# A change to a kernel

A Trainium2 kernel in Tile. Each change is traced through the code before it is run; then its result is given, and at the end why.

## The inputs

From the reference program:

~~~python
D_MODEL = 1024
BATCH = 1
SEQ = 1024
DEPTH = 2
MIX_WIDTH = D_MODEL
GM_GROUPS = 4
GM_CH = MIX_WIDTH // 2 // GM_GROUPS
GM_CHUNK = 128
GM_WIDTH = GM_GROUPS * GM_CH
ATT_HEADS = 8
ATT_HD = MIX_WIDTH // 2 // ATT_HEADS
ATT_WIDTH = ATT_HEADS * ATT_HD
DILATED_PATTERNS = ((128, 1), (512, 4), (2048, 16))
ATT_BLOCK = 128
DIL_PAD = ATT_BLOCK * 16
IN_EVEN = 2 * GM_WIDTH + 3 * ATT_WIDTH + MIX_WIDTH
RW_HEAD = 64
RW_HEADS = D_MODEL // RW_HEAD
RW_DECAY_LORA = 64
RW_AAA_LORA = 64
RMS_EPS = 1e-6
LNX_EPS = 64e-5
N_EVEN = (DEPTH + 1) // 2
N_ODD = DEPTH // 2
kernel_name = "hybrid_gmlp_dilated_alibi_rwkv7"
_first_inputs = setup_inputs
~~~

The reference program's inputs, by name, type and shape:

~~~text
x: float32 [1, 1024, 1024]
ln_even: float32 [1, 1024]
w_in_even: float32 [1, 1024, 3584]
gm_norm: float32 [1, 4, 128]
gm_ws: float32 [1, 4, 128, 128]
gm_b: float32 [1, 4, 128]
w_out_even: float32 [1, 1024, 1024]
ln_odd: float32 [1, 1024]
rw_mu: float32 [1, 6, 1024]
rw_wr: float32 [1, 1024, 1024]
rw_wk: float32 [1, 1024, 1024]
rw_wv: float32 [1, 1024, 1024]
rw_wg: float32 [1, 1024, 1024]
rw_w0: float32 [1, 1024]
rw_w1: float32 [1, 1024, 64]
rw_w2: float32 [1, 64, 1024]
rw_a0: float32 [1, 1024]
rw_a1: float32 [1, 1024, 64]
rw_a2: float32 [1, 64, 1024]
rw_kk: float32 [1, 1024]
rw_ka: float32 [1, 1024]
rw_rk: float32 [1, 16, 64]
rw_lnw: float32 [1, 1024]
rw_lnb: float32 [1, 1024]
rw_wo: float32 [1, 1024, 1024]
final_norm: float32 [1024]
~~~

## The kernel

This version passes the check below. Parts that the changes do not touch are left out, as marked.

~~~python
import math
from contextlib import ExitStack
import concourse.bass as bass
import concourse.tile as tile
from concourse import mybir
from concourse._compat import with_exitstack
F32 = mybir.dt.float32
F32R = mybir.dt.float32r
I32 = mybir.dt.int32
AF = mybir.ActivationFunctionType
OP = mybir.AluOpType
AX = mybir.AxisListType
S = 1024
D = 1024
P = 128
KT = D // P
NB = S // P
CB = 256
GW = 512
HD = 64
NHD = 16
NC = 16
CH = 64
EPS = 1e-6
BIG = 1e30
C0 = math.exp(-0.5)
MAN = {mybir.EngineType.PE, mybir.EngineType.DVE, mybir.EngineType.Activation}
ENG = {mybir.EngineType.PE, mybir.EngineType.DVE, mybir.EngineType.Activation, mybir.EngineType.Pool}
N4 = 34
LQ = 3
SQ = 5
GELU0 = math.sqrt(2.0 / math.pi)
GELU1 = 0.044715 * GELU0
NY = 4
NA = 6
NT = 4
XD = 6
GR = 9
FT = ((("BK", 3), ("BK", 3), ("BK", 3)), (("Nt", 1), ("tm", 1), ("FX", 1)), (("UV", 3), ("UV", 3), ("UV", 3)))
N2 = 7
EVEN_PLAN = (
# ... lines 42 to 60 stand in the diff
        yield name, int(tok[len(name):])
def bc(ap, n, p=P):
    return bass.AP(tensor=ap.tensor, offset=ap.offset, ap=[[0, p], [1, n]])
class Ctx:
    def s4(self, shape, dtype, name):
        return self.p4.tile(shape, dtype, name=name, tag="s4", bufs=N4)
    def s2(self, shape, dtype, name):
        return self.p2.tile(shape, dtype, name=name, tag="s2", bufs=N2)
    def bA(self, shape, name):
        return self.ps.tile(shape, F32, name=name, tag="bA", bufs=3)
    def bB(self, shape, name):
        return self.ps.tile(shape, F32, name=name, tag="bB", bufs=1)
    def bC(self, shape, name):
        return self.ps.tile(shape, F32, name=name, tag="bC", bufs=2)
    def bD(self, shape, name):
        return self.ps.tile(shape, F32, name=name, tag="bD", bufs=1)
def split(g, raw, shape, name, sub):
    nc = g.nc
    hi, lo = g.s4(shape, F32R, name + "h"), g.s4(shape, F32R, name + "l")
    nc.scalar.activation(hi, raw, AF.Copy)
    sub.tensor_tensor(lo, raw, hi.bitcast(F32), OP.subtract)
    return hi, lo
def load_half(g, w, c0, i):
    raw = g.s4([P, 4, CB], F32, "wraw")
    g.nc.sync.dma_start(raw, w[i * 512:(i + 1) * 512, c0:c0 + CB].rearrange("(k p) c -> p k c", p=P))
    return raw
def split_wk(g, raws, sub=None):
    return [split(g, raw, [P, 4, CB], "w", sub or (g.nc.vector if i else g.nc.gpsimd)) for i, raw in enumerate(raws)]
def wk(t):
    return (lambda k: t[k // 4][0][:, k % 4, :]), (lambda k: t[k // 4][1][:, k % 4, :])
def load_wk(g, w, c0, sub=None):
    return wk(split_wk(g, [load_half(g, w, c0, i) for i in range(2)], sub))
def load_m(g, w, c0, i):
    raw = g.s4([P, KT, P], F32, "wraw")
    g.nc.sync.dma_start(raw, w[:, c0 + i * P:c0 + (i + 1) * P].rearrange("(k p) c -> p k c", p=P))
    return raw
def split_wm(g, raws, sub=None):
    return [split(g, raw, [P, KT, P], "w", sub or (g.nc.vector if i else g.nc.gpsimd)) for i, raw in enumerate(raws)]
def wm(t):
    return (lambda k, m: t[m][0][:, k, :]), (lambda k, m: t[m][1][:, k, :])
def load_wm(g, w, c0):
    return wm(split_wm(g, [load_m(g, w, c0, i) for i in range(2)]))
def mm3(nc, ps, ah, al, bh, bl):
    n = 0
    for k in range(KT):
        for a, b in ((ah, bh), (ah, bl), (al, bh)):
            nc.tensor.matmul(ps, a(k), b(k), start=(n == 0), stop=(n == 3 * KT - 1))
            n += 1
def token_major(g, x, w, evac, fs=(0, 1)):
    tokens_major(g, x, ((w, evac),), fs)
def tokens_major(g, x, parts, fs=(0, 1), ahead=lambda b, i: None):
    ps = [None] * len(parts)
    for b in range(4 * fs[0], 4 * fs[-1] + 4):
        sl = slice((b % 4) * P, (b % 4 + 1) * P)
        for i, ((wh, wl), evac) in enumerate(parts):
            if b % 2 == 0:
                ps[i] = g.bA([P, 2, CB], "pj")
            ahead(b, i)
            mm3(g.nc, ps[i][:, b % 2, :], lambda k: x[0][k // 2, b // 4][:, k % 2, sl],
                lambda k: x[1][k // 2, b // 4][:, k % 2, sl], wh, wl)
            if b % 2:
                evac(b // 2, ps[i])
def chan_major(g, x, w, evac, fs=(0, 1)):
    wh, wl = w
    for f in fs:
        for m in range(2):
            ps = g.bA([P, 512], "pj")
            mm3(g.nc, ps, lambda k: wh(k, m), lambda k: wl(k, m),
                lambda k: x[0][k // 2, f][:, k % 2, 0:512], lambda k: x[1][k // 2, f][:, k % 2, 0:512])
            evac(m, f, ps)
def rstd(g, ss, scale, eps, n):
    nc = g.nc
    v = g.sm.tile([P, n], F32, name=f"rv{n}")
    nc.vector.tensor_scalar(v, ss, scale, eps, op0=OP.mult, op1=OP.add)
    s = g.sm.tile([P, n], F32, name=f"rs{n}")
    nc.scalar.activation(s, v, AF.Sqrt)
    r = g.sm.tile([P, n], F32, name=f"rr{n}")
    nc.vector.reciprocal(r, s)
    t = g.sm.tile([P, n], F32, name=f"rt{n}")
    nc.vector.tensor_tensor(t, r, r, OP.mult)
# ... lines 141 to 161 left out
def even_layer(g, a):
# ... lines 163 to 179 left out
    def scale(b, n=1):
        for i in range(n):
            sl = slice(i * D // n, (i + 1) * D // n)
            nc.vector.scalar_tensor_tensor(xt[b][:, sl], xt[b][:, sl], rs[b], lnb[:, sl], op0=OP.mult, op1=OP.mult)
    def transposed(b, qs=(0, 1)):
        sl = slice((b % 4) * P, (b % 4 + 1) * P)
# ... lines 186 to 194 left out
    def ev_v(c):
        def f(b2, ps):
# ... lines 197 to 202 left out
            for i in range(2):
                nc.sync.dma_start(g.dv_d[2 * c + i][:, 2 * b2:2 * b2 + 2],
                                  vt[:, :, 2 * i:2 * i + 2].bitcast(F32).rearrange("p j h e d -> p j h (e d)"))
        return f
    def ev_qk(c, dram, scale):
        def fn(m, f, ps):
# ... lines 209 to 212 left out
            sl = slice(f * 512, (f + 1) * 512)
# ... lines 214 to 217 left out
    def ev_va(c):
        st["va"] = [g.s4([P, 4, CB], F32, "va") for _ in range(2)]
        def fn(b2, ps):
            v = st["va"][b2 // 2][:, 2 * (b2 % 2):2 * (b2 % 2) + 2, :]
# ... lines 222 to 287 left out
    plan = list(order(EVEN_PLAN))
# ... lines 289 to 312 left out
    with g.tc.manual_schedule(engines=MAN):
# ... lines 314 to 316 left out
        for q in range(2):
            t += split_wk(g, wr[0][q:q + 1], nc.vector)
            if q:
                st1 = stat(1)
            transposed(0, (q,))
        w0.append((wk(t), ev_v(0)))
        st1()
# ... lines 324 to 342 left out
    for kind, c in plan:
# ... lines 344 to 355 left out
        for p in list(obs):
# ... lines 357 to 359 left out
def gmlp_consts(g, a):
# ... lines 361 to 367 left out
    for gi in range(4):
        nc.gpsimd.affine_select(ws[:, gi, :], ws[:, gi, :], pattern=[[-1, P]], compare_op=OP.is_ge,
                                fill=0.0, base=0, channel_multiplier=1)
# ... lines 371 to 376 left out
def bias_tiles(g):
    nc, tc = g.nc, g.tc
    with tc.tile_pool(name="bias", bufs=1, reuse_waits="tile") as bp:
        di = bp.tile([P, S], I32, name="di")
        nc.gpsimd.iota(di, pattern=[[-1, S]], base=896, channel_multiplier=1)
# ... lines 382 to 398 left out
        ve.tensor_scalar(t, dist, 0.0, None, op0=OP.is_ge)
# ... lines 400 to 409 left out
class Attention:
# ... lines 411 to 416 left out
    def head(self, h):
# ... lines 418 to 421 left out
        rh, rl = slice(r0, r0 + HD), slice(HD - r0, P - r0)
# ... lines 423 to 488 left out
        for f in range(2):
# ... lines 490 to 493 left out
            sl = slice(f * 512, (f + 1) * 512)
            nc.vector.tensor_tensor(ob[:, sl], ob[:, sl], rb.rearrange("p j t -> p (j t)"), OP.mult)
        return ob
def even_out(g, a, hT):
# ... lines 498 to 500 left out
    with tc.tile_pool(name="e3", bufs=2, reuse_waits="tile") as pool:
# ... lines 502 to 506 left out
        for b in range(NB):
# ... lines 508 to 515 left out
            for c2 in range(2):
# ... lines 517 to 520 left out
                cs = slice(c2 * 512, (c2 + 1) * 512)
# ... lines 522 to 535 left out
def odd_params(g, a):
# ... lines 537 to 560 left out
    g.smask = g.s2([P, 8, CH], F32, "smask")
# ... lines 562 to 573 left out
def lora(g, hT, wt, TH, UA):
    nc = g.nc
    for f in range(2):
# ... lines 577 to 589 left out
        sl = slice(f * 512, (f + 1) * 512)
# ... lines 591 to 626 left out
class Prep:
# ... lines 628 to 646 left out
    def __call__(self, p, f, pk):
        g, nc, pool = self.g, self.g.nc, self.pool
        sl = slice(f * 512, (f + 1) * 512)
        kk, rk = g.pr[:, 8, p:p + 1], g.pr[:, 10, p:p + 1]
        c3 = lambda t: t.rearrange("p (c t) -> p c t", t=CH)
# ... lines 652 to 669 left out
        nc.gpsimd.tensor_copy(g.EC[:, p, f * 8:(f + 1) * 8, None], E3[:, :, CH - 1:CH])
        AR = pool.tile([P, 8, 2, CH], F32, name="AR", bufs=2)
        BK = pool.tile([P, 8, 2, CH], F32, name="BK", bufs=2)
        nc.vector.scalar_tensor_tensor(AR[:, :, 0, 1:CH], c3(ks)[:, :, 1:CH], kk, E3[:, :, 0:CH - 1],
# ... lines 674 to 695 left out
def odd_layer(g, a, hT, wt, out):
# ... lines 697 to 708 left out
    def ev_v(c):
        def fn(b2, ps):
            t = g.s2([P, 2, 2, CB // 2], F32, "rt")
            for j in range(2):
                nc.scalar.activation(t[:, j].rearrange("p e (q d) -> p e q d", d=CH),
                                     ps[:, j].rearrange("p (q e d) -> p e q d", e=2, d=CH), AF.Copy)
                nc.sync.dma_start(g.v_d[(2 * b2 + j) * P:(2 * b2 + j + 1) * P, :, c * P:(c + 1) * P], t[:, j])
# ... lines 716 to 797 left out
        g.nc.scalar.dma_start(g.sg_d[n % KT, :, f * 512:(f + 1) * 512], t)
    def pieces(self):
        for n in range(2 * KT):
            ps = self.g.bA([P, 512], "pj")
            for k in range(KT):
                self.mm(n, ps, k)
                if k == KT - 1:
                    self.finish(n, ps)
                yield
def norms(g):
    nc = g.nc
    g.rn = rn = g.consts.tile([P, NB, 32], F32, name="rn")
    for c2 in range(2):
        for e in range(2):
            for b in range(2):
                l0 = ((2 * e + b) * 2 + c2) * 8
                src = bass.AP(tensor=g.ss_d.tensor, offset=g.ss_d.offset + e * KT * S + c2 * 64 + 32 * b,
                              ap=[[S, 8], [128, NB], [1, 32]])
                nc.sync.dma_start(rn[l0:l0 + 8], src)
    nc.vector.tensor_scalar(rn[0:64], rn[0:64], 1e-24, None, op0=OP.max)
    nc.vector.reciprocal(rn[0:64], rn[0:64])
    nc.vector.tensor_copy(rn[64:128], rn[0:64])
class Rwkv:
    def __init__(self, g, pool):
        nc = g.nc
        self.g, self.pool = g, pool
        self.T = {}
        self.rings = {}
        X = self.ring("X", 0, 1, [P, 2, KT, CH])
        for e in range(2):
            nc.gpsimd.memset(X[32 + 64 * e:64 + 64 * e, :, :, 0:32], 0.0)
        self.Ws = pool.tile([P, KT, CH], F32, name="Ws")
    def ring(self, name, c, n, shape):
        k = name, c % n
        if k not in self.rings:
            self.rings[k] = self.g.s4(shape, F32, name)
        return self.rings[k]
    def load(self, c):
        g, nc = self.g, self.g.nc
        A = self.ring("A", c, NA, [P, KT, 2, CH])
        nc.sync.dma_start(A, g.A_d[:, c])
        BK = self.pool.tile([P, KT, 2, CH], F32, name="BK", bufs=3)
        nc.sync.dma_start(BK, g.BK_d[:, c])
        self.T[c] = dict(A=A, BK=BK)
    def load_uv(self, c):
        g, nc, pool = self.g, self.g.nc, self.pool
        UV = pool.tile([P, 2, KT, CH], F32, name="UV", bufs=3)
        v = g.v_d[c * CH:(c + 1) * CH]
        for e in range(2):
            r = 64 - 64 * e
            nc.sync.dma_start(UV[r:r + 64, e].rearrange("t q d -> t (q d)"), v[:, e])
        self.T[c]["UV"] = UV
    def scores(self, c, qq):
        g, nc, t = self.g, self.g.nc, self.T[c]
        A, BK = t["A"], t["BK"]
        if qq == 0:
            t["MY"] = self.ring("MY", c, NY, [P, NHD, CH])
        pm = self.pm[:, :, qq]
        for i in range(4):
            q = 4 * qq + i
            for j in range(2):
                for e in range(2):
                    r, o = slice(64 * e, 64 * e + 64), slice(64 * (e ^ j), 64 * (e ^ j) + 64)
                    nc.tensor.matmul(pm[o, e, i], BK[r, q, e ^ j], A[r, q, 1], start=True, stop=True)
        nc.scalar.activation(t["MY"].rearrange("p (e q) t -> p e q t", e=2)[:, :, 4 * qq:4 * qq + 4], pm, AF.Copy)
    def alphas(self, c):
        g, nc, t = self.g, self.g.nc, self.T[c]
        M = self.ring("M", c // 2, 2, [P, 2, KT, CH])
        t["AK"] = AK = self.ring("AK", c // 2, 3, [P, 2, KT, CH])[:, c % 2]
        pa, pk = g.bC([P, KT, CH], "pt"), g.bC([P, KT, CH], "pt")
        for q in range(KT):
            for e in range(2):
                r = slice(64 * e, 64 * e + 64)
                nc.tensor.matmul(pa[r, q], t["A"][r, q, 0], t["BK"][r, q, e], start=True, stop=True)
            for e in range(2):
                r, o = slice(64 * e, 64 * e + 64), slice(64 - 64 * e, 128 - 64 * e)
                nc.tensor.matmul(pk[o, q], t["BK"][r, q, 1 - e], t["A"][r, q, 0], start=True, stop=True)
        nc.scalar.activation(M[:, c % 2], pa, AF.Copy)
        nc.scalar.activation(AK, pk, AF.Copy)
    def store_M(self, b2):
# ... lines 878 to 884 stand in the diff
        if c < NC - 1:
            v = BK.rearrange("p q j t -> p q (j t)")
            g.nc.gpsimd.tensor_tensor(v, v, g.EC[:, :, c:c + 1].to_broadcast([P, KT, P]), OP.mult)
    def transposed(self, c):
        g, nc = self.g, self.g.nc
        if c < NC - 1:
            BK = self.T[c]["BK"]
            self.T[c]["BKT"] = BKT = self.ring("BKT", c, NT, [P, KT, P])
            for q in range(2):
                pt = g.bC([P, 4, P], "pt")
# ... lines 895 to 907 stand in the diff
        g, nc, pool = self.g, self.g.nc, self.pool
        Nf = pool.tile([P, 1056], F32, name="Nt", bufs=1)
        Nt = Nf[:, 0:1024].rearrange("p (t s) -> p t s", s=32)
        m = g.MA_d[b2]
        for par in range(2):
            nc.sync.dma_start(Nf[64 * par:64 * par + 64, 0:1024], m.rearrange("k c q t s -> (k c q) (t s)"))
        self.T[2 * b2]["Nt"] = Nf, Nt
    def inverse_p(self, b2):
        g, nc, pool = self.g, self.g.nc, self.pool
        Xf = pool.tile([P, 544], F32, name="xm", bufs=1)
        nc.gpsimd.memset(Xf, 0.0)
        DN = pool.tile([P, 2, 4, 8, 8], F32, name="DN", bufs=1)
        D, Nd = DN[:, 0], DN[:, 1]
        nc.gpsimd.memset(D, 0.0)
        nc.gpsimd.tensor_copy(D.rearrange("p k c t -> p k (c t)")[:, :, 0:64:9],
                              g.rn[:, b2].rearrange("p (k t) -> p k t", t=8))
        self.blank = Xf, D, Nd
    def inverse_a(self, b2):
        g, nc, pool = self.g, self.g.nc, self.pool
        Nf, Nt = self.T[2 * b2]["Nt"]
        Xf, D, Nd = self.blank
        X = Xf[:, 0:512].rearrange("p (c t) -> p c t", t=32)
        r = g.rn[:, b2].rearrange("p (k t) -> p k t", t=8)
        nc.vector.tensor_tensor(Nd, Nf.rearrange("p (k z) -> p k z", z=264)[:, :, 0:256]
                                .rearrange("p k (t s) -> p k t s", s=32)[:, :, :, 0:8],
                                r[:, :, :, None].to_broadcast([P, 4, 8, 8]), OP.mult)
        self.T[2 * b2]["inv"] = Nt, X, D, Nd, Xf
        self.diag(D, Nd, 1, 5)
    def diag(self, D, Nd, t0, t1):
        nc = self.g.nc
        for t in range(t0, t1):
            tv = self.tmp()[:, :4 * t * t].rearrange("p (k c s) -> p k c s", k=4, c=t)
            nc.vector.tensor_tensor(tv, D[:, :, 0:t, 0:t], Nd[:, :, t, 0:t][:, :, None, :].to_broadcast([P, 4, t, t]),
                                    OP.mult)
            nc.vector.tensor_reduce(D[:, :, 0:t, t], tv, AX.X, OP.add)
    def inverse_d(self, b2):
        nc = self.g.nc
        Nt, X, D, Nd, Xf = self.T[2 * b2]["inv"]
        self.diag(D, Nd, 5, 8)
        Xd = Xf.rearrange("p (k z) -> p k z", z=136)[:, :, 0:128].rearrange("p k (c t) -> p k c t", t=32)
        for par in range(2):
            h = slice(64 * par, 64 * par + 64)
            nc.vector.tensor_copy(Xd[h, :, :, 0:8], D[h, :, par:8:2])
        nc.vector.tensor_copy(Nd, D.rearrange("p k c t -> p k t c"))
        self.rows = (s for i in range(1, 4) for s in self.inverse_b(b2, i))
    def inverse_b(self, b2, i):
        g, nc = self.g, self.g.nc
        Nt, X, _, D = self.T[2 * b2]["inv"][:4]
        n, k = 4 * i, 8 * i
        R = g.sm.tile([P, 12, 8], F32, name="R", bufs=1)
        step = 1024 // (n * k)
        for r0 in range(0, 8, step):
            r1 = min(8, r0 + step)
            sh = [P, r1 - r0, n, k]
            tv = self.tmp()[:, :(r1 - r0) * n * k].rearrange("p (r c s) -> p r c s", c=n, s=k)
            nc.vector.tensor_tensor(tv, Nt[:, k + r0:k + r1, 0:k][:, :, None].to_broadcast(sh),
                                    X[:, 0:n, 0:k][:, None].to_broadcast(sh), OP.mult)
            nc.vector.tensor_reduce(R.rearrange("p c r -> p r c")[:, r0:r1, 0:n], tv, AX.X, OP.add)
            yield
        tv = self.tmp()[:, :8 * n * 8].rearrange("p (c t s) -> p c t s", t=8, s=8)
        nc.vector.tensor_tensor(tv, D[:, i][:, None].to_broadcast([P, n, 8, 8]),
                                R[:, 0:n][:, :, None].to_broadcast([P, n, 8, 8]), OP.mult)
        nc.vector.tensor_reduce(X[:, 0:n, k:k + 8], tv, AX.X, OP.add)
        yield
    def inverse_c(self, b2):
        X, xd = self.T[2 * b2]["inv"][1], self.g.XT_d[b2]
        for par in range(2):
            self.g.nc.sync.dma_start(xd[:, :, :, :, par].rearrange("k c q a t -> (k c q) a t"),
                                     X[64 * par:64 * par + 64])
    def load_X(self, b2):
        X, xd = self.ring("X", b2, 1, None), self.g.XT_d[b2]
        for k in range(4):
            b = k % 2
            self.g.nc.sync.dma_start(X[32 * k:32 * k + 32, :, :, 32 * b:32 * b + 32].rearrange("p c q t -> p (c q) t"),
                                     xd[k].rearrange("c q a e t -> (a e) (c q) t"))
    def merge_x(self, b2):
        nc, X = self.g.nc, self.ring("X", b2, 1, None)
        self.T[2 * b2]["mg"] = mg = self.pool.tile([P, 2, KT, 32], F32, name="rt", bufs=2)
        nc.vector.transpose(mg.rearrange("p c q t -> p (c q) t"), X.rearrange("p c q t -> p (c q) t")[:, :, 0:32])
    def merge_a(self, b2):
        g, nc = self.g, self.g.nc
        X, M = self.ring("X", b2, 1, None), self.ring("M", b2, 2, None)
        pt = g.bC([P, 2, KT, 32], "pt")
        self.T[2 * b2]["mh"] = mh = self.pool.tile([P, 2, KT, 32], F32, name="rt", bufs=2)
        for c in range(2):
            for q in range(KT):
                for e in range(2):
                    r, o = slice(64 * e + 32, 64 * e + 64), slice(64 * e, 64 * e + 32)
                    nc.tensor.matmul(pt[o, c, q], M[r, c, q, 0:32], X[r, c, q, 32:64], start=True, stop=True)
        for e in range(2):
            o = slice(64 * e, 64 * e + 32)
            nc.scalar.activation(mh[o], pt[o], AF.Copy)
    def merge_b(self, b2):
        g, nc = self.g, self.g.nc
        X, mg, mh = self.ring("X", b2, 1, None), self.T[2 * b2]["mg"], self.T[2 * b2]["mh"]
        pt = g.bC([P, 2, KT, 32], "pt")
        for c in range(2):
            for q in range(KT):
                for e in range(2):
                    o = slice(64 * e, 64 * e + 32)
                    nc.tensor.matmul(pt[o, c, q], mg[o, c, q], mh[o, c, q], start=True, stop=True)
        for e in range(2):
            o = slice(64 * e, 64 * e + 32)
            nc.scalar.activation(X[o, :, :, 32:64], pt[o], AF.Copy)
    def Wkeys(self, c):
        g, nc, t = self.g, self.g.nc, self.T[c]
        self.pw = pw = g.bA([P, KT, CH], "ch")
        for q in range(KT):
            for e in range(2):
                o, r = slice(64 * e, 64 * e + 64), slice(64 - 64 * e, 128 - 64 * e)
                nc.tensor.matmul(pw[o, q], t["AK"][r, q], t["UV"][r, e, q], start=q == 0, stop=False)
            yield
    def W(self, c):
        g, nc, t = self.g, self.g.nc, self.T[c]
        rest = self.Ystate(c - 1) if c else iter(())
        for q in range(KT):
            for e in range(2):
                o = slice(64 * e, 64 * e + 64)
                nc.tensor.matmul(self.pw[o, q], t["A"][o, q, 0], t["S"][o, q],
                                 start=False, stop=q == KT - 1)
            next(rest, None)
        nc.scalar.activation(self.Ws, self.pw, AF.Copy)
        next(rest, None)
    def U(self, c):
        g, nc, t = self.g, self.g.nc, self.T[c]
        X = self.ring("X", c // 2, 1, None)
        pu = g.bA([P, KT, CH], "ch")
        rest = self.Wkeys(c + 1) if c < NC - 1 else iter(())
        for q in range(KT):
            for e in range(2):
                o = slice(64 * e, 64 * e + 64)
                nc.tensor.matmul(pu[o, q], X[o, c % 2, q], self.Ws[o, q], start=True, stop=True)
            next(rest, None)
        for e in range(2):
            o = slice(64 * e, 64 * e + 64)
            nc.scalar.activation(t["UV"][o, e], pu[o], AF.Copy)
    def new_S(self, c):
        S = self.pool.tile([P, KT, CH], F32, name="S", bufs=3)
        self.T[c]["S"] = S
        return S
    def keep(self, c):
        g = self.g
        if c < NC - 1:
            S = self.new_S(c + 1)
            g.nc.gpsimd.tensor_tensor(S, self.T[c]["S"], g.EC[:, :, c:c + 1].to_broadcast([P, KT, CH]), OP.mult)
    def state(self, c):
        g, nc, t = self.g, self.g.nc, self.T[c]
        if c < NC - 1:
            pd = g.bA([P, KT, CH], "ch")
            for q in range(KT):
                for e in range(2):
                    r = slice(64 * e, 64 * e + 64)
                    nc.tensor.matmul(pd[r, q], t["BKT"][:, q, r], t["UV"][:, e, q], start=True, stop=True)
            S = self.T[c + 1]["S"]
            nc.vector.tensor_tensor(S, pd, S, OP.add)
    def Yout(self, c):
        g, nc, t = self.g, self.g.nc, self.T[c]
        self.py = g.bD([P, KT, CH], "py")
        for q in range(KT):
            for e in range(2):
                nc.tensor.matmul(self.py[64 - 64 * e:128 - 64 * e, q], t["MY"][:, 8 * e + q], t["UV"][:, e, q],
                                 start=q == 0, stop=False)
    def Ystate(self, c):
        g, nc, t = self.g, self.g.nc, self.T[c]
        py, Y = self.py, self.Y
        for q in range(KT):
            for e in range(2):
                r, o = slice(64 * e, 64 * e + 64), slice(64 - 64 * e, 128 - 64 * e)
                nc.tensor.matmul(py[o, q], t["A"][r, q, 1], t["S"][r, q], start=False, stop=q == KT - 1)
            if q < KT - 1:
                yield
        yield
# ... lines 1080 to 1086 stand in the diff
        def zs(i):
            nc.gpsimd.memset(self.new_S(0), 0.0)
        self.pm = g.bB([P, 2, 2, 4, CH], "pm")
        ops = dict(L=gate.load, wx=gate.split, xl=gate.load_x, ld=self.load,
                   g=lambda i: [next(gate.rest, None) for _ in range(i)],
# ... lines 1092 to 1098 stand in the diff
    def ops(self, b, gate):
        c = 2 * b
        return dict(
            U=lambda i: self.U(c + i), st=lambda i: self.state(c + i), keep=lambda i: self.keep(c + i),
            W=lambda i: self.W(c + i), sc=lambda i: self.scores(c + 4 + i // 2, i % 2),
            al=lambda i: self.alphas(c + 4 + i), sM=lambda i: self.store_M(b + 2 + i),
            lM=lambda i: self.load_M(b + 2 + i), ip=lambda i: self.inverse_p(b + 2 + i),
            ia=lambda i: self.inverse_a(b + 2 + i),
            ie=lambda i: self.inverse_d(b + 2 + i), ib=lambda i: [next(self.rows, None) for _ in range(i)],
            ic=lambda i: self.inverse_c(b + 1 + i), lX=lambda i: self.load_X(b + 1 + i),
# ... lines 1109 to 1115 stand in the diff
            gx=lambda i: b + KT + i < 2 * KT and gate.split(b + KT + i),
            Yd=lambda i: self.store_Y(b + i))
    def new_Y(self):
        self.Y = self.pool.tile([P, 2, KT, CH], F32, name="Y", bufs=1)
    def step(self, b, gate):
        self.new_Y()
        ops = self.ops(b, gate)
        for name, i in order(SCAN_STEP):
            ops[name](i)
    def end(self, gate, o):
        g = self.g
        ops = self.ops(NB - 2, gate)
        def store_Y(i):
            self.store_Y(NB - 2 + i)
            if i == 0:
                self.new_Y()
        self.new_Y()
        ops.update(Yd=store_Y, S=lambda i: o.setup_norm() if i else o.setup(), Sb=lambda i: o.bonus(), Lr=o.load, Ls=o.split, Fl=o.operands, Fm=o.centre, Fv=o.variance, Fy=o.scaled,
                   Ft=o.gated, Fs=o.parts, Pl=o.residual, p=o.project, Pn=o.norm, Po=o.store)
        for name, i in order(SCAN_END):
            ops[name](i)
class Out:
    def __init__(self, g, a, out, pool):
        self.g, self.a, self.out, self.pool = g, a, out, pool
        self.raw, self.w, self.T = {}, {}, {}
        self.rest = self.pieces()
    def setup(self):
        g, a, nc = self.g, self.a, self.g.nc
        self.lnw = g.s4([P, D], F32, "lnw")
        nc.sync.dma_start(self.lnw, bc(a["rw_lnw"], D))
        self.bor = g.s4([NHD, S], F32, "bor")
        nc.sync.dma_start(self.bor, g.bo_d.rearrange("e q s -> (e q) s"))
    def setup_norm(self):
        g = self.g
        self.fn = g.s4([P, D], F32, "fn")
        fn = self.a["final_norm"]
        g.nc.sync.dma_start(self.fn, bass.AP(tensor=fn.tensor, offset=fn.offset, ap=[[0, P], [1, D]]))
        self.junk = g.s4([P, D], F32, "junk")
    def bonus(self):
        g, nc = self.g, self.g.nc
        self.bon = g.sm.tile([P, NB, NHD], F32, name="bon", bufs=1)
        pt = g.bC([P, NB, NHD], "pt")
        for b in range(NB):
            nc.tensor.transpose(pt[:, b], self.bor[:, b * P:(b + 1) * P], g.ident[0:NHD, 0:NHD])
        nc.scalar.activation(self.bon, pt, AF.Copy)
    def load(self, j):
        g, c, i = self.g, j // 2, j % 2
        self.raw[j] = raw = g.s4([P, 4, CB], F32, "wraw")
        src = self.a["rw_wo"][0][i * 512:(i + 1) * 512, c * CB:(c + 1) * CB]
        g.nc.sync.dma_start(raw, src.rearrange("(k p) c -> p k c", p=P))
    def split(self, j):
        nc = self.g.nc
        self.w[j] = split(self.g, self.raw.pop(j), [P, 4, CB], "w", nc.vector if j % 3 == 0 else nc.gpsimd)
    def operands(self, b):
        g, nc = self.g, self.g.nc
        t = self.T.setdefault(b, {})
        Y, vt, t["sq"] = [self.pool.tile([P, 1056 if k == "Nt" else 1024], F32, name=k, bufs=n)[:, 0:1024]
                          .rearrange("p (h d) -> p h d", d=CH) for k, n in FT[b % len(FT)]]
        nc.sync.dma_start(Y, g.Y_d[b])
        nc.sync.dma_start(vt.rearrange("p h d -> p (h d)"), g.v_d[b * P:(b + 1) * P].rearrange("t e c -> t (e c)"))
        sg = g.s4([P, KT, P], F32, "sg")
        nc.sync.dma_start(sg, g.sg_d[:, :, b * P:(b + 1) * P].rearrange("q p t -> p q t"))
        t.update(Y=Y, v=vt, sg=sg)
    def centre(self, b):
        g, nc, t = self.g, self.g.nc, self.T[b]
        Y = t["Y"]
        mu = g.sm.tile([P, NHD], F32, name="gmu")
        nc.vector.tensor_reduce(mu, Y, AX.X, OP.add)
        nc.vector.tensor_scalar(mu, mu, 1.0 / CH, None, op0=OP.mult)
        nc.gpsimd.tensor_tensor(Y, Y, mu[:, :, None].to_broadcast([P, NHD, CH]), OP.subtract)
        nc.scalar.activation(t["sq"], Y, AF.Square)
    def variance(self, b):
        g, nc, t = self.g, self.g.nc, self.T[b]
        var = g.sm.tile([P, NHD], F32, name="gvar")
        nc.vector.tensor_reduce(var, t["sq"], AX.X, OP.add)
        t["rs"] = rstd(g, var, 1.0 / CH, 64e-5, NHD)
        vt = t["v"]
        nc.gpsimd.tensor_tensor(vt, vt, self.bon[:, b][:, :, None].to_broadcast([P, NHD, CH]), OP.mult)
    def scaled(self, b):
        nc, t = self.g.nc, self.T[b]
        Y = t["Y"]
        nc.vector.tensor_tensor(Y, Y, t["rs"][:, :, None].to_broadcast([P, NHD, CH]), OP.mult)
        Yv = Y.rearrange("p (e q) d -> p e q d", e=2)
        nc.gpsimd.tensor_tensor(Yv, Yv, self.lnw.rearrange("p (q e d) -> p e q d", e=2, d=CH), OP.mult)
        y2 = t["sq"].rearrange("p (q e) d -> p q e d", e=2)
        nc.gpsimd.tensor_tensor(y2.rearrange("p q e d -> p e q d"), Yv, t["v"].rearrange("p (e q) d -> p e q d", e=2), OP.add)
    def gated(self, b):
        g, nc, t = self.g, self.g.nc, self.T[b]
# ... lines 1204 to 1212 left out
    def parts(self, b):
        t = self.T[b]
        t["yh"], t["yl"] = split(self.g, t["sg"], [P, KT, P], "y", self.g.nc.gpsimd)
    def residual(self, b):
        self.T.setdefault(b, {})["x1"] = x1 = self.g.s4([P, D], F32, "x1")
        self.g.nc.sync.dma_start(x1, self.g.x1_d[b])
    def pieces(self):
        g, nc = self.g, self.g.nc
        for b in range(NB):
            t = self.T.setdefault(b, {})
# ... lines 1223 to 1237 left out
    def norm(self, b):
        g, nc = self.g, self.g.nc
        x1 = self.T[b]["x1"]
# ... lines 1241 to 1244 left out
    def store(self, b):
        self.g.nc.sync.dma_start(self.out[0, b * P:(b + 1) * P, :], self.T[b]["x1"])
@with_exitstack
def build(ctx, tc, a, out):
# ... lines 1249 to 1254 left out
    g.sm = ctx.enter_context(tc.tile_pool(name="small", bufs=2))
    g.p4 = pool(name="p4")
    g.p2s = ctx.enter_context(ExitStack())
    g.p2 = g.p2s.enter_context(tc.tile_pool(bufs=1, name="p2", side="right"))
# ... lines 1259 to 1261 left out
    nc.gpsimd.iota(jp, pattern=[[1, P]], base=0, channel_multiplier=-1)
# ... lines 1263 to 1273 left out
    g.A_d = dram.tile([P, NC, KT, 2, CH], F32, name="A_d")
    g.BK_d = dram.tile([P, NC, KT, 2, CH], F32, name="BK_d")
# ... lines 1276 to 1279 left out
    g.MA_d = [dram.tile([4, 2, KT, 32, 32], F32, name=f"MA_{b}") for b in range(NB)]
    g.XT_d = [dram.tile([4, 2, KT, 16, 2, 32], F32, name=f"XT_{b}") for b in range(NB)]
    g.Y_d = [dram.tile([P, NHD, CH], F32, name=f"Y_{b}") for b in range(NB)]
# ... lines 1283 to 1303 left out
~~~

## The check

Each version is built for the chip and then run in the instruction-level simulator with its race detector on. The run must end, and the outputs must be finite and agree with the reference within bounds. A version can fail by a data race, a semaphore race, a deadlock, NaN or inf, wrong values, a read of memory that it has not written, or a refusal by the build. The simulator fills memory that was never written with NaN and refuses most reads of bytes that still belong to an earlier tile. Tile gives a tile its slot at its first write; tiles of one tag take their slots in the order in which the code first writes them, while other ready work may be reordered; a deadlock over slots is found when the kernel is built.

## Change 1, to the kernel above

~~~diff
--- before.py
+++ after.py
@@ -42,19 +42,19 @@
     "q0 k0 h0 z2 h1 q1 h2 k1 h3 va0 s0 h4 u0 h5 z3 h6 z0 h7 va1 s1 u1 z1")
 SCAN_START = (
     "g4 L2 g4 L4 L3 g7 al0 al1 sM0 ip0 wx2 g2 sc0 L7 g2 sc1 dec0 L9 uv0 ld2 g3 wx3 sc2 g2 wx4 sc3 dec1 g2 lM0 T0 "
-    "ld3 L6 g4 msk0 ia0 L5 g2 al2 wx5 g2 sc4 T1 ld4 g3 al3 sM1 ie0 sc5 dec2 g3 wx6 ib8 sc6 g2 sc7 dec3 uv1 T2 zs0 "
-    "g3 ic0 g4 wx7 msk1 ip1 lM1 lX0 keep0 g4 T3 g5 L8 mx0 xl0 V0 ma0 g2 wx8 xl1 ia1 msk2 g2 xl2 mb0 ie1 W0 ld5 "
-    "msk3 g2 xl3 ib3")
+    "ld3 L6 g4 mA0 mY0 ia0 L5 g2 al2 wx5 g2 sc4 T1 ld4 g3 al3 sM1 ie0 sc5 dec2 g3 wx6 ib8 sc6 g2 sc7 dec3 uv1 T2 "
+    "zs0 g3 ic0 g4 wx7 mA1 mY1 ip1 lM1 lX0 keep0 g4 T3 g5 L8 mx0 xl0 V0 uv2 ma0 g2 wx8 xl1 ia1 mA2 g2 xl2 mb0 ie1 "
+    "W0 ld5 mA3 g2 xl3 ib3")
 SCAN_STEP = (
-    "U0 al0 ib2 st0 al1 sM0 uv0 Y0 keep1 ib1 W1 sc0 ib1 U1 uv1 ld6 st1 sc1 ib1 ic0 dec0 Y1 lM0 W2 keep2 ip0 lX0 "
-    "gx1 sc2 Yd0 T0 msk0 g2 ia0 sc3 g2 mx0 ma0 ie0 g2 dec1 T1 mb0 msk1 g3 ib3 ld7 gl2")
+    "U0 al0 ib2 st0 al1 Y0 uv1 keep1 mA0 mA1 W1 sM0 sc0 ib3 ld6 U1 sc1 g1 mY0 mY1 ic0 st1 dec0 lM0 Y1 g1 W2 keep2 "
+    "ip0 lX0 gx1 uv2 sc2 Yd0 T0 g1 sc3 ia0 ld7 mx0 ma0 dec1 ie0 g2 mb0 g2 T1 g2 ib3 gl2")
 SCAN_END = (
-    "Lr1 S0 Fl0 uv0 U0 g1 Fm0 ib2 Lr5 Lr2 st0 Y0 keep1 g1 ib1 W1 Lr6 uv1 ib1 Lr7 Ls5 U1 ib1 ic0 Ls2 gx1 lX0 Ls7 "
-    "st1 Sb0 Y1 Ls1 Ls6 Fv0 W2 keep2 Fl1 mx0 g4 ma0 g2 mb0 Yd0 Lr0 g2 Pl1 U2 Fm1 Fy0 st2 Fv1 Lr4 Lr3 Fy1 Y2 W3 "
-    "Ls0 Ft0 Ls3 U3 Fs0 Y3 R3 Ft1 Pl0 Ls4 Fl2 Fl3 Fm2 Pl7 Fm3 Fv2 Pl3 Fs1 p5 p3 Fy2 Fv3 p4 Fy3 p2 p5 p27 Fl4 S1 "
-    "Ft2 Pl4 p2 Pl2 Fl5 Fs2 Pl6 p6 Fm4 Yd1 p5 Fm5 Fv4 Fy4 Ft3 p11 p16 Fs3 Fv5 Fy5 p3 p2 Pn1 Ft4 Pn0 Fs4 p4 p21 "
-    "Fl7 Fl6 Fm6 Fm7 Pl5 Fv6 Ft5 p12 p2 Fs5 Fy6 Fv7 p30 Fy7 Po1 Pn2 Pn4 p13 Po2 Ft6 Fs6 Pn3 p14 Ft7 Po0 Po4 p13 "
-    "Fs7 p3 p27 Pn5 Pn6 p26 Po6 Po5 Pn7 Po3 Po7")
+    "Lr1 S0 Fl0 U0 ib2 g1 Fm0 Lr5 Lr2 st0 Y0 keep1 mY0 mY1 g1 W1 ib3 Lr6 uv1 Lr7 Ls5 U1 Ls2 gx1 lX0 Ls7 ic0 st1 "
+    "Sb0 Y1 Ls1 Ls6 Fv0 W2 keep2 Fl1 mx0 g4 ma0 g2 mb0 Yd0 Lr0 g2 Pl1 U2 Fm1 Fy0 st2 Fv1 Lr4 Lr3 Fy1 Y2 W3 Ls0 "
+    "Ft0 Ls3 U3 Fs0 Y3 R3 Ft1 Pl0 Ls4 Fl2 Fl3 Fm2 Pl7 Fm3 Fv2 Pl3 Fs1 p5 p3 Fy2 Fv3 p4 Fy3 p2 p5 p27 Fl4 S1 Ft2 "
+    "Pl4 p2 Pl2 Fl5 Fs2 Pl6 p6 Fm4 Yd1 p5 Fm5 Fv4 Fy4 Ft3 p11 p16 Fs3 Fv5 Fy5 p3 p2 Pn1 Ft4 Pn0 Fs4 p4 p21 Fl7 "
+    "Fl6 Fm6 Fm7 Pl5 Fv6 Ft5 p12 p2 Fs5 Fy6 Fv7 p30 Fy7 Po1 Pn2 Pn4 p13 Po2 Ft6 Fs6 Pn3 p14 Ft7 Po0 Po4 p13 Fs7 "
+    "p3 p27 Pn5 Pn6 p26 Po6 Po5 Pn7 Po3 Po7")
 def order(text):
     for tok in text.split():
         name = tok.rstrip("0123456789")
@@ -878,7 +878,7 @@
         M = self.ring("M", b2, 2, None)
         for k in range(4):
             b = k % 2
-            self.g.nc.scalar.dma_start(self.g.MA_d[b2][k].rearrange("c q t s -> t (c q) s"),
+            self.g.nc.sync.dma_start(self.g.MA_d[b2][k].rearrange("c q t s -> t (c q) s"),
                                      M[32 * k:32 * k + 32, :, :, 32 * b:32 * b + 32].rearrange("p c q s -> p (c q) s"))
     def decayed(self, c):
         g, BK = self.g, self.T[c]["BK"]
@@ -895,13 +895,16 @@
                 for i in range(4):
                     nc.tensor.transpose(pt[:, i, :], BK[:, 4 * q + i].rearrange("p j t -> p (j t)"), g.ident)
                 nc.scalar.activation(BKT[:, 4 * q:4 * q + 4], pt, AF.Copy)
-    def masks(self, c):
+    def mask_AK(self, c):
+        nc, t = self.g.nc, self.T[c]
+        for r in (slice(0, 64), slice(64, 128)):
+            nc.gpsimd.affine_select(t["AK"][r], t["AK"][r], pattern=[[0, KT], [1, CH]], compare_op=OP.is_ge, fill=0.0,
+                                    base=-1, channel_multiplier=-1)
+    def mask_MY(self, c):
         nc, t = self.g.nc, self.T[c]
         for r in (slice(0, 64), slice(64, 128)):
             nc.gpsimd.affine_select(t["MY"][r], t["MY"][r], pattern=[[0, NHD], [1, CH]], compare_op=OP.is_ge, fill=0.0,
                                     base=0, channel_multiplier=-1)
-            nc.gpsimd.affine_select(t["AK"][r], t["AK"][r], pattern=[[0, KT], [1, CH]], compare_op=OP.is_ge, fill=0.0,
-                                    base=-1, channel_multiplier=-1)
     def tmp(self):
         return self.pool.tile([P, 1024], F32, name="tm", bufs=1)
     def load_M(self, b2):
@@ -1080,7 +1083,7 @@
         nc.scalar.activation(Y[:, c % 2], py, AF.Copy)
     def store_Y(self, b):
         for e in range(2):
-            self.g.nc.scalar.dma_start(self.g.Y_d[b].rearrange("(c t) h d -> t c h d", c=2)[:, :, 8 * e:8 * e + 8],
+            self.g.nc.sync.dma_start(self.g.Y_d[b].rearrange("(c t) h d -> t c h d", c=2)[:, :, 8 * e:8 * e + 8],
                                      self.Y[64 - 64 * e:128 - 64 * e])
     def start(self, gate):
         g, nc = self.g, self.g.nc
@@ -1092,7 +1095,7 @@
                    sc=lambda i: self.scores(i // 2, i % 2), al=self.alphas, sM=self.store_M, lM=self.load_M,
                    ip=self.inverse_p, ia=self.inverse_a, ie=self.inverse_d, ib=lambda i: [next(self.rows, None) for _ in range(i)],
                    ic=self.inverse_c, lX=self.load_X, mx=self.merge_x, ma=self.merge_a, mb=self.merge_b,
-                   dec=self.decayed, T=self.transposed, msk=self.masks,
+                   dec=self.decayed, T=self.transposed, mA=self.mask_AK, mY=self.mask_MY,
                    uv=self.load_uv, V=lambda i: list(self.Wkeys(i)), W=self.W, keep=self.keep, zs=zs)
         for name, i in order(SCAN_START):
             ops[name](i)
@@ -1109,7 +1112,7 @@
             mx=lambda i: self.merge_x(b + 1 + i), ma=lambda i: self.merge_a(b + 1 + i),
             mb=lambda i: self.merge_b(b + 1 + i), dec=lambda i: self.decayed(c + 4 + i),
             T=lambda i: self.transposed(c + 4 + i), Y=lambda i: self.Yout(c + i),
-            msk=lambda i: self.masks(c + 4 + i), R=lambda i: list(self.Ystate(c + i)),
+            mA=lambda i: self.mask_AK(c + 4 + i), mY=lambda i: self.mask_MY(c + 2 + i), R=lambda i: list(self.Ystate(c + i)),
             uv=lambda i: self.load_uv(c + 2 + i), ld=lambda i: c + i < NC and self.load(c + i),
             g=lambda i: [next(gate.rest, None) for _ in range(i)],
             gl=lambda i: b + KT + i < 2 * KT and gate.load(b + KT + i),
~~~

### Trace

1. Hunks in order.
- SCAN_START: `msk` becomes `mA` and `mY`, `uv2` is added, and `mY2`/`mY3` are absent. Touches rings AK and MY and tag UV (bufs=3).
- SCAN_STEP: `uv1`, `uv2`, `ld6`, `ld7`, `ib3`, `sM0`, `mA`, `mY` and `g` are moved. Touches UV, BK (3), A (NA=6), M, MY, AK, the inverse generator and bA.
- SCAN_END: `uv0` is gone, `mY0 mY1` are added, and `ib`, `ic0`, `lX0` are placed anew. Touches XT_d, X, xm and UV.
- `store_M`: DMA from scalar to sync, on MA_d.
- `masks` is split into `mask_AK` and `mask_MY`.
- `store_Y`: DMA from scalar to sync.
- `start` dictionary: `mA`, `mY`. `ops` dictionary: `mA` at c+4+i, `mY` at c+2+i.

2. MY: does every chunk get its mask before `Yout`? START writes chunks 0 to 3 with `sc0` to `sc7` and masks 0 and 1; `mY0` follows `sc1` and `mY1` follows `sc3`. Step b=0 (c=0) runs `mY0 mY1` on chunks 2 and 3 and reads 0 and 1. Step b=3 (c=6) masks 8 and 9, which step 2 wrote as c+4 and c+5. Step b=5 (c=10) masks 12 and 13 and writes 14 and 15. END (c=12) masks 14 and 15 before Y2 and Y3. Each chunk is masked once, before its read.

3. MY slots: the ring has NY=4, so chunk c+4 overwrites chunk c. In the step `Y0` precedes `sc0`, and `Y1` precedes `sc2`. `mY0 mY1` touch slots (c+2)%4 and (c+3)%4, written in the previous step. This closes by order.

4. AK: `al0 ... al1` write c+4 and c+5 before `mA0 mA1`. The ring of 3 pairs holds b, b+1 and b+2. The first reader is `Wkeys(c+2)` inside U1 of the next step, after the mask. In START `mA0` precedes `V0`; `mA1`, `mA2` and `mA3` all follow their `al`. `affine_select` stays on GpSimd with SBUF operands, as legal as in `masks`.

5. UV with bufs=3: `load_uv` uses c+2+i. `uv1` loads c+3 into the slot of chunk c, whose last readers are st0 and Y0; both precede `uv1`. `uv2` loads c+4 into the slot of c+1, last read by st1 and Y1; both precede it. Is `UV` present for `Wkeys`? Step 0: U0 reads UV(1), from START; U1 reads UV(2), from START's `uv2`. Step 3 (c=6): U1 reads UV(8), loaded by step 2's `uv2` (4+4). END: U1 reads UV(14), loaded in step 5 (10+4), and U2 reads UV(15), loaded by END's `uv1`. The entry `T[c+4]` exists since `ld` runs at c+6 and c+7 one step earlier, and START has `ld2` to `ld5`. Dropping `uv0` is sound.

6. Loads: `ld6` writes A ring slot (c+6)%6 = c%6. Its last reader is `Ystate(c)`, drained in `W1`: eight `next` calls in the loop and one after it. `W1` precedes `ld6`. BK(c+6) takes the slot of c+3, whose `transposed` ran as T1 in the previous step. `ld7` takes A(c+1), last read in `W2`, and BK(c+4), last read by `T0`; both stand earlier. Closed.

7. Inverse generator: how many yields does `rows` need? i=1: n·k=32, step 32, 1+1=2. i=2: 128, step 8, 1+1=2. i=3: 288, step 3, r0=0,3,6, 3+1=4. The total is 8. Per step: `ib3` at the end of the previous step, then `ib2` and `ib3`, 3+2+3=8. END: step 5's `ib3`, then `ib2 ib3`, again 8. X is complete after `ib3` in each case.

8. Gate work and PSUM: per step the old count of `g` is 2+2+2+3=9, and the new one is 1+1+1+2+2+2=9. bA has 3 buffers: at `U1` there are pu, pw and one gate tile; at `st1` pu has been copied out and pd takes its place. py (bufs=1) goes Y0, W1, Y1, W2. No cycle appears.

9. DMA queues: `store_M` and `store_Y` go to sync. The Trainium skill's DMA page names a completion wait as the ordering between a DMA's write and a later DMA's read; Tile generates those waits from the code order. `sM0` precedes `lM0` in START and in the step, so MA_d has its writer first. M slot (b+2)%2 is last read by `merge_a(b)` in step b-1, before `al0`. Y is stored in `Yd0` after `W2`.

10. XT_d: `inverse_c(b2)` writes `self.g.XT_d[b2]` and `load_X(b2)` reads it. Which comes first in each plan? START: `g3 ic0 g4 ... lM1 lX0`, writer first. Step: `mY0 mY1 ic0 st1 ... ip0 lX0`, writer first; b=0 handles block 1 and b=5 handles block 6.

11. END: the text is `Ls5 U1 Ls2 gx1 lX0 Ls7 ic0 st1`. With `ops(NB - 2)`, b=6, so `lX0` is `load_X(7)` and `ic0` is `inverse_c(7)`. The loop `for name, i in order(SCAN_END): ops[name](i)` calls them in that order. The old text had `ib1 ic0 Ls2 gx1 lX0`. Does another write to XT_d[7] exist earlier? `g.XT_d` holds a separate DRAM tile for each b, `XT_{b}`, and the only printed writer is `inverse_c`, called for blocks 0 in START, 1 to 6 in the steps and 7 only here. So all four DMAs of `load_X(7)` read a DRAM tile with no writer before them.

12. Could Tile reorder to save it? Dependencies follow traced accesses: a read traced before the write gives write-after-read, so `inverse_c` could only come later. There is also no first write to give XT_7 its slot. If the read went ahead, the bytes would be NaN.

13. Remaining END places: `lX0` stands after `U1`, so overwriting the single X ring slot is sound. `mx0 ma0 mb0` follow, then `U2`. `Fl2` takes UV slots only after `Y3 R3`.

14. Weighing: masks, UV slots, A/BK slots and generator counts all close. The one fault is certain on every schedule: in SCAN_END `lX0` precedes `ic0`, so XT_d[7] is read before anything writes it. The forecast is failure as a read of never-written memory, ahead of the NaN that would follow from it.

Verdict before the run: it reads memory that it has not written, or goes out of bounds (chance of passing: 3 in 100).

### Result

The version produced NaN or inf.

~~~text
NonfiniteError: XT_7_144 has 16384 nan elements, 100%
~~~

## Trying a fix

Step 11 found it: `lX0` runs `load_X(7)` before `ic0` runs `inverse_c(7)`. The message's `XT_7` is that DRAM tile, and 16384 = 2·8·16·2·32 is one `xd[k]` quarter, all NaN. `ic0` must precede `lX0`; after `U1` its rows are complete.

~~~diff
--- before.py
+++ after.py
@@ -50,5 +50,5 @@
     "ip0 lX0 gx1 uv2 sc2 Yd0 T0 g1 sc3 ia0 ld7 mx0 ma0 dec1 ie0 g2 mb0 g2 T1 g2 ib3 gl2")
 SCAN_END = (
-    "Lr1 S0 Fl0 U0 ib2 g1 Fm0 Lr5 Lr2 st0 Y0 keep1 mY0 mY1 g1 W1 ib3 Lr6 uv1 Lr7 Ls5 U1 Ls2 gx1 lX0 Ls7 ic0 st1 "
+    "Lr1 S0 Fl0 U0 ib2 g1 Fm0 Lr5 Lr2 st0 Y0 keep1 mY0 mY1 g1 W1 ib3 Lr6 uv1 Lr7 Ls5 U1 ic0 Ls2 gx1 lX0 Ls7 st1 "
     "Sb0 Y1 Ls1 Ls6 Fv0 W2 keep2 Fl1 mx0 g4 ma0 g2 mb0 Yd0 Lr0 g2 Pl1 U2 Fm1 Fy0 st2 Fv1 Lr4 Lr3 Fy1 Y2 W3 Ls0 "
     "Ft0 Ls3 U3 Fs0 Y3 R3 Ft1 Pl0 Ls4 Fl2 Fl3 Fm2 Pl7 Fm3 Fv2 Pl3 Fs1 p5 p3 Fy2 Fv3 p4 Fy3 p2 p5 p27 Fl4 S1 Ft2 "
~~~

`inverse_c(7)` now writes all of `XT_d[7]` before `load_X(7)` reads it. The eight yields end at `ib3`, ahead of `ic0`, and `lX0` still follows `U1`, the last reader of the old X. No tile or slot is added, and `Fl1` still comes later. The NaN may have hidden a second fault in the moved masks or UV loads, but their orders recount cleanly, so a pass is likely. Chance of passing: 91 in 100.

The patched version passed the check.

The run confirms the order as the whole fault: with `ic0` ahead of `lX0` the version passes, so nothing that this check can see lay hidden behind it. The patched version was not run on a chip. It is a cure that gives up only the late place of `ic0`; the change's other hunks stay, but no run tested any of them alone. Moving `lX0` behind `ic0`, still ahead of `mx0`, would also put the writer first.

## Why change 1 failed

The deciding rule is Tile's, not a line of the kernel: it derives dependencies from the order in which the code traces accesses, so a read traced before its writer gets no wait on it. In the kernel before the change, `ic0` stood ahead of `lX0` in `SCAN_END`, and that order alone supplied the wait. A chip would be harmed too: X for block 7 would come from whatever DRAM held, and the inverse computed for that block would never be used.

The trace in hindsight. The forecast before the run was right in cause and place, and step 11 decided it. Step 14 is false in "ahead of the NaN that would follow from it": the message reports NaN in the DRAM tile itself, and no separate failure for an unwritten read came first. Step 12's "no first write to give XT_7 its slot" did not keep the failing version from building and running. Step 1 is wrong to list `lX0` among the tokens placed anew in `SCAN_END`: it stands between `gx1` and `Ls7` in both texts, and it was `ic0` that moved from before it to behind it.

The recounts hold: 2+2+4 = 8 generator steps, 9 gate steps before and after, the UV slots and the mask order. The patched version leaves the masks, `uv`, `ld` and both sync DMA moves unchanged, so its pass clears them together in the simulator. Step 11 claims its single writer from printed lines only, and the message agrees. The loop that calls `step` is in left-out lines, so the range of `b` from 0 to 5 in the recounts is inferred.

To carry over. When a schedule string is reordered, check in every section, the tail included, that the token that writes a tile's data stands before the token that reads it, here a DRAM tile's store before its load, with the block index worked out for both.
